# A change to a kernel

A Trainium2 kernel in raw Bass. Each change is traced through the code before it is run; then its result is given, and at the end why.

## The inputs

From the reference program:

~~~python
D_MODEL = 1024
BATCH = 1
SEQ = 1024
DEPTH = 1
DEC_BATCH = 8
DEC_SEQ = 8
PAST_LEN = 8192
PAGE_SIZE = 128
EPS = 1e-6
CONV_W = 4
LRU_WIDTH = D_MODEL
LRU_BLOCKS = 16
LRU_BLOCK = LRU_WIDTH // LRU_BLOCKS
LRU_C = 8.0
GLA_HEADS = 4
GLA_DK = D_MODEL // (2 * GLA_HEADS)
GLA_DV = D_MODEL // GLA_HEADS
GLA_RANK = 16
GLA_TAU = 16.0
GLA_CHUNK = 64
SSD_HEADS = 16
SSD_HEADDIM = D_MODEL // SSD_HEADS
SSD_WIDTH = SSD_HEADS * SSD_HEADDIM
SSD_GROUPS = 2
SSD_STATE = 64
SSD_CHUNK = 64
SSD_CONV_CH = SSD_WIDTH + 2 * SSD_GROUPS * SSD_STATE
MEM_TOKENS = 256
XA_HEADS = 4
XA_HD = D_MODEL // XA_HEADS
D_FF = 256 * (-(-(8 * D_MODEL) // (3 * 256)))
N_BRANCH = 3
IN_SIZES = (LRU_WIDTH, LRU_WIDTH,
            GLA_HEADS * GLA_DK, GLA_HEADS * GLA_DK, GLA_HEADS * GLA_DV, GLA_HEADS * GLA_DV, GLA_RANK,
            SSD_WIDTH, SSD_CONV_CH, SSD_HEADS,
            N_BRANCH * D_MODEL)
N_IN = sum(IN_SIZES)
kernel_name = 'hybrid_lru_gla_ssd_decoder_step'
~~~

The reference program's inputs, by name, type and shape:

~~~text
x_prompt: float32 [1, 1024, 1024]
x_sample: float32 [8, 8, 1024]
mem_prompt: float32 [1, 256, 1024]
state_lru_h: float32 [1, 8, 1024]
state_lru_conv: float32 [1, 8, 3, 1024]
state_gla_S: float32 [1, 8, 4, 128, 256]
state_ssd_h: float32 [1, 8, 16, 64, 64]
state_ssd_conv: float32 [1, 8, 3, 1280]
cache_mem_k: float32 [1, 8, 256, 4, 256]
cache_mem_v: float32 [1, 8, 256, 4, 256]
norm_mix: float32 [1, 1024]
w_in: float32 [1, 1024, 10528]
lru_conv_w: float32 [1, 4, 1024]
lru_conv_b: float32 [1, 1024]
lru_wa: float32 [1, 16, 64, 64]
lru_ba: float32 [1, 1024]
lru_wx: float32 [1, 16, 64, 64]
lru_bx: float32 [1, 1024]
lru_lambda: float32 [1, 1024]
w_lru_out: float32 [1, 1024, 1024]
gla_w_alpha: float32 [1, 16, 512]
gla_b_alpha: float32 [1, 512]
gla_norm: float32 [1, 256]
w_gla_out: float32 [1, 1024, 1024]
ssd_conv_w: float32 [1, 4, 1280]
ssd_conv_b: float32 [1, 1280]
ssd_dt_bias: float32 [1, 16]
ssd_a_log: float32 [1, 16]
ssd_d: float32 [1, 16]
ssd_norm: float32 [1, 1024]
w_ssd_out: float32 [1, 1024, 1024]
w_mix_out: float32 [1, 1024, 1024]
norm_xattn: float32 [1, 1024]
norm_mem: float32 [1, 1024]
w_xq: float32 [1, 1024, 1024]
w_xk: float32 [1, 1024, 1024]
w_xv: float32 [1, 1024, 1024]
w_xo: float32 [1, 1024, 1024]
norm_ffn: float32 [1, 1024]
w_ffn_gate: float32 [1, 1024, 2816]
w_ffn_up: float32 [1, 1024, 2816]
w_ffn_down: float32 [1, 2816, 1024]
norm_final: float32 [1024]
~~~

## The kernel

This version passes the check below. Parts that the changes do not touch are left out, as marked.

~~~python
from contextlib import ExitStack
import concourse.bass as bass
from concourse import mybir
F32 = mybir.dt.float32
F32R = mybir.dt.float32r
ALU = mybir.AluOpType
ACT = mybir.ActivationFunctionType
AX_X = mybir.AxisListType.X
P = 128
D = 1024
DT = D // P
LP = 1024
NB = 8
LS = 8
TS = NB * LS
T = LP + TS
TT = LP // P
# ... lines 18 to 26 left out
XH, XD = 4, 256
# ... lines 28 to 36 left out
R_NMIX, R_NX, R_NFFN, R_NFIN, R_NMEM, R_NSSD, R_GLA, NROW = 40, 41, 42, 43, 44, 45, 46, 47
Q_CONV, Q_CW, Q_CB, QROW = 0, 24, 28, 29
def plan():
    w, jobs = [], ["pk0", "pk1"] + [f"xt{c}" for c in range(TT + 1)]
    def use(tiles, *names):
        jobs.extend(names)
        if len(tiles) == 2 and len(w) % SLOTS == SLOTS - 1:
            tiles = tiles[::-1]
        w.extend((*tile, names[-1]) for tile in tiles)
# ... lines 46 to 49 left out
    for t in range(DT):
        use([("in", C_LX + t * P)], f"lx{t}")
        use([("in", C_LG + t * P)], f"lg{t}")
        jobs.extend([f"lr{t}", f"li{t}"])
    jobs.append("lt")
# ... lines 55 to 57 left out
    for h in range(GH):
        jobs.append(f"ga{h}")
# ... lines 60 to 62 left out
        jobs.append(f"gt{h}")
        for v in range(2):
            use([("in", C_R + h * DV + v * P)], f"gr{h}_{v}")
        jobs.extend(f"go{h}_{c}" for c in range(TT + 1))
    out_jobs(1, "gla_out")
    jobs.append("dtt")
    for t in range(CT):
        use([("in", C_XBC + t * P)], f"sx{t}")
        if t:
            jobs.append(f"st{t - 1}")
    for t in range(DT):
# ... lines 74 to 87 stand in the diff
        if t in (4, 5):
            jobs.append(f"mt{t - 4}")
    for t in range(DT):
        use([("xk", t * P)], f"mk{t}")
        if t == 1:
            jobs.append("xn")
        if t == 6:
            jobs.append("kt0")
    for t in range(DT):
        use([("xv", t * P)], f"mv{t}")
        if t == 1:
            jobs.append("kt1")
        if t == 3:
            jobs.append("vt0")
    jobs.append("vt1")
    for t in range(DT):
        use([("xq", t * P)], f"xq{t}")
    jobs.append("xs0")
    for c in range(TT + 1):
        if c + 1 < TT:
            jobs.append(f"xs{c + 1}")
        if c == TT:
            jobs.append(f"xs{c}")
        jobs.extend([f"xp{c}", f"xv{c}"])
    for t in range(DT):
        use([("xo", t * P)], f"xo{t}")
    jobs.append("fn")
# ... lines 115 to 120 left out
    jobs.extend(f"yt{c}" for c in range(TT + 1))
    return w, jobs
# ... lines 123 to 128 left out
def build(nc, ins, outs, stop=99):
    I, O = ins, outs
    ctx = ExitStack()
    with ctx:
        def sb(name, shape, dt=F32):
            return ctx.enter_context(nc.sbuf_tensor(name, shape, dt))
        def sem(name):
            return ctx.enter_context(nc.semaphore(name))
# ... lines 137 to 140 left out
        HALF = 4 * DT * T
        Hh = at("Hh", [P, DT, T], F32R, 0)
        Hl = at("Hl", [P, DT, T], F32R, HALF)
        Yh = at("Yh", [P, DT, T], F32R, 2 * HALF)
        Yl = at("Yl", [P, DT, T], F32R, 3 * HALF)
# ... lines 146 to 159 left out
        ones = sb("ones", [P, P])
# ... lines 161 to 167 left out
        YT = sb("YT", [P, T // 2])
        rmask = YT[:].bitcast(mybir.dt.bfloat16)
        PV = sb("PV", [P, DT, NROW])
# ... lines 171 to 174 left out
        NSC = sb("NSC", [P, DT])
        LAM = sb("LAM", [P, 4, DT])
        EPSC = sb("EPSC", [P, 1])
        ST = sb("ST", [P, 48])
        def wk(i, n=WT, off=0):
            return WK[:, i * WT + off:i * WT + off + n]
        PS = ctx.enter_context(nc.psum_tensor("PS", [P, 2, 3, 512], F32))
        PM = ctx.enter_context(nc.psum_tensor("PM", [P, 2, 512], F32))
        DTK = wk(7, 288).rearrange("p (s c h) -> p s c h", s=2, c=TT + 1)
        H_ssd = wk(7, 512, 288)
        CBM = wk(7, 256, 800)
        DBC = wk(7, SH, 1056)
        DTB, ALOG = wk(7, SH, 1072), wk(7, SH, 1088)
        DAB = wk(6, 128, D)
# ... lines 189 to 192 left out
        def EC(c):
            return wk(4, 32, D + 48 * (c % 2))
        def WJ(c):
# ... lines 196 to 201 stand in the diff
            if g == 0:
                return Ylf[0:n, :, c * P:c * P + n]
            return wk(6)[0:n, 0:8 * n].rearrange("p (h i) -> p h i", h=8)
# ... lines 205 to 231 left out
        z_scr = nc.dram_tensor("z_scr", ((TT + 1) * P, D), F32, kind="Internal").ap()
# ... lines 233 to 247 left out
        def ready(eng, name):
            n = JOB[name]
            eng.wait_ge(ps_ready[n % 2], n // 2 + 1)
        def read(eng, name):
            n = JOB[name]
            eng.wait_ge(ps_free[n % 2], n // 2 + 1)
        def free_set(eng, name):
            n = JOB[name]
            if n >= 2:
                eng.wait_ge(ps_free[n % 2], n // 2)
        def branch_done(eng, b):
# ... lines 259 to 262 left out
            else:
                eng.wait_ge(S("sy_lo"), 2 * (TT + 1))
        def sum_stored(eng, b, t):
            eng.wait_ge(S(f"m_put{t % 2}"), 16 * (b * DT // 2 + t // 2 + 1))
        def pset(name):
            return PS[:, JOB[name] % 2]
        def done(ins, name):
            ins.then_inc(ps_ready[JOB[name] % 2], 1)
        def freed(ins, name):
            ins.then_inc(ps_free[JOB[name] % 2], 1)
        n_stores = [0]
        sems = {}
        def S(name):
            if name not in sems:
                sems[name] = sem(name)
            return sems[name]
        def seqs(ap):
            return ap[:, LP:T].rearrange("p (b l) -> p b l", b=NB)
        def bc(ap, n):
            return ap.unsqueeze(2).broadcast_to([ap.shape[0], ap.shape[1], n])
        def mid(ap, n):
            return ap.unsqueeze(1).broadcast_to([ap.shape[0], n, ap.shape[1]])
# ... lines 285 to 304 left out
            def link(ins):
                chain[0] += 1
                ins.then_inc(masks, 1)
                pool.wait_ge(masks, chain[0])
# ... lines 309 to 383 left out
        def _(pe):
# ... lines 385 to 409 left out
            def turn(out, in_, n):
                return pe.transpose(out, in_, ident[0:n, 0:n])
# ... lines 412 to 462 left out
            for h in range(GH):
# ... lines 464 to 502 left out
                for c in range(TT + 1):
# ... lines 504 to 506 left out
                    free_set(pe, name)
                    cols = slice(c * P, c * P + n)
                    pe.matmul(pset(name)[0:n, 1, 0:n], KT[:, cols], QT[:, cols], start=True, stop=True)\
                        .then_inc(S("att"), 1)
                    if c < TT:
                        for i in range(2):
# ... lines 513 to 515 left out
                            pe.matmul(PM[:, 0, 0:256] if i == 0 else pset(name)[:, 2, 0:256],
# ... lines 517 to 532 left out
                    else:
# ... lines 534 to 537 left out
                        for b in range(NB):
                            e = h * 24 + 16 + b
                            pe.wait_ge(S("s_upd"), e - 1)
                            pe.matmul(PM[:, 0, 0:256] if b % 2 == 0 else pset(name)[:, 2, 0:256], KEm[:, b, :], V[0:TS, c, :],
# ... lines 542 to 554 left out
            bT, cT = wk(0), wk(1)
            b_tok = wk(2).rearrange("p (c n) -> p c n", c=TT + 1)
            pe.wait_ge(S("dt_in"), 64)
            free_set(pe, "dtt")
            for c in range(TT + 1):
                n = P if c < TT else TS
                mm = turn(pset("dtt")[0:n, 0, c * SH:(c + 1) * SH], wk(6)[0:SH, c * P:c * P + n], SH)
            done(mm, "dtt")
            def turn_tile(name, src):
                free_set(pe, name)
                for c in range(TT + 1):
                    n = P if c < TT else TS
                    mm = turn(pset(name)[0:n, c // 4, (c % 4) * P:(c % 4 + 1) * P], src[:, c * P:c * P + n], P)
                done(mm, name)
            for t in range(CT):
                done(project(f"sx{t}", FIRST_W["in", C_XBC + t * P], Hh, Hl), f"sx{t}")
                if t:
                    pe.wait_ge(S("s_act"), t)
                    turn_tile(f"st{t - 1}", wk(4) if t - 1 < DT else bT)
            for t in range(DT + 1):
# ... lines 575 to 579 left out
                else:
                    free_set(pe, "qt")
                    pe.wait_ge(S("sconv"), CT)
                    for k in range(CT):
                        mm = turn(pset("qt")[0:27, k // 4, (k % 4) * P:(k % 4 + 1) * P], CQ[:, k, :], P)
                    done(mm, "qt")
            def sums(c):
                n = P if c < TT else TS
                cols = slice(c * P, c * P + n)
                le, gt = (m_le, m_gt) if c < TT else (s_le, s_gt)
                da = DTK[0:n, 1, c, :]
                if c == 0:
                    pe.wait_ge(S("s_act"), CT)
                    pe.wait_ge(S("dt_done"), 1)
                    read(pe, f"st{CT - 2}")
# ... lines 595 to 600 stand in the diff
                    pe.matmul(PM[:, 0, 32:48], ones[:], da, start=True, stop=True)
# ... lines 602 to 611 stand in the diff
                name = f"ss{q}"
                pe.wait_ge(S("r"), q + 1)
                free_set(pe, name)
                m = 512 // n
                for i in range(8 // m):
                    mm = pe.matmul(pset(name)[0:n, i, :].rearrange("p (h i) -> p h i", i=n), gt[:],
                                   RM(q)[:, i * m:(i + 1) * m], start=True, stop=True)
                done(mm, name)
            def products(q):
                c, g = divmod(q, 2)
                n = P if c < TT else TS
                cols = slice(c * P, c * P + n)
                name = f"sy{q}"
                pe.wait_ge(S("m"), q + 1)
                pe.wait_ge(S("xdt"), q + 1)
                free_set(pe, name)
                ps = pset(name)
                if c < TT:
                    if q >= 2:
                        read(pe, f"sy{q - 2}")
                    else:
                        pe.wait_ge(S("h_zero"), 1)
                    pe.matmul(ps[0:n, 1, :], cT[64 * g:64 * g + 64, cols], H_ssd[64 * g:64 * g + 64],
                              start=True, stop=True)
                    pe.matmul(ps[64 * g:64 * g + 64, 2, :].rearrange("p (k w) -> p k w", k=4),
                              b_tok[0:n, c, 64 * g:64 * g + 64], XW(q), start=True, stop=True)
                for h in range(8):
                    mm = pe.matmul(ps[0:n, 0, h * HD:(h + 1) * HD], RM(q)[:, h], XDT(q)[:, h // 2, h % 2],
                                   start=True, stop=True)
# ... lines 641 to 661 stand in the diff
                mm = turn(pset("po")[:, 0, k * P:(k + 1) * P], H_ssd[:, k * P:(k + 1) * P], P)
            done(mm, "po")
# ... lines 664 to 669 stand in the diff
                pe.wait_ge(S(f"h_in{b % 2}"), 16 * 2 * (b // 2 + 1))
                free_set(pe, name)
                for k in range(4):
                    mm = turn(pset(name)[:, 0, k * P:(k + 1) * P], wk(0, P, b % 2 * 512 + k * P), P)
                done(mm, name)
            turn_state(0)
            for b in range(NB):
                name = f"ub{b}"
                pe.wait_ge(S("bm"), b + 1)
                free_set(pe, name)
# ... lines 680 to 686 left out
                for g in range(2):
                    mm = pe.matmul(PM[0:TS, g, :], CZ[64 * g:64 * g + 64, b, :],
# ... lines 689 to 691 left out
                read(pe, f"ub{b}")
                free_set(pe, name)
                for k in range(4):
# ... lines 695 to 705 stand in the diff
                return
            def sum_squares(i, k):
                pe.wait_ge(S("nrm_sq"), i * DT + k + 1)
                for c in range(TT + 1):
                    n = P if c < TT else TS
                    mm = pe.matmul(PM[0:n, 0, c:c + 1], wk(4 + k % 2)[:, c * P:c * P + n], ones[:, 0:1],
                                   start=(k == 0 and c == 0), stop=(k == DT - 1), skip_group_check=True)
                mm.then_inc(S("nrm_mm"), 1)
            def spread(i, name):
                pe.wait_ge(S("nrm_rs"), i + 1)
                free_set(pe, name)
                for c in range(TT + 1):
                    n = P if c < TT else TS
                    mm = pe.matmul(pset(name)[:, c // 3, c % 3 * P:c % 3 * P + n],
                                   ST[0:n, c:c + 1].broadcast_to([n, P]), ident[0:n, 0:n], start=True, stop=True)
                done(mm, name)
            def turn_memory(i):
                name = f"mt{i}"
                pe.wait_ge(S("mem_scaled"), 2)
                free_set(pe, name)
                for k in range(DT):
                    mm = turn(pset(name)[:, k // 4, k % 4 * P:(k % 4 + 1) * P], MV[:, i, k * P:(k + 1) * P], P)
                done(mm, name)
            def project_memory(name, w):
                pe.wait_ge(w_split, w + 1)
                free_set(pe, name)
# ... lines 732 to 736 left out
            def turn_kv(name, src, last):
                read(pe, last)
                free_set(pe, name)
                for m in range(2):
                    for t in range(4):
                        mm = turn(pset(name)[:, m, t * P:(t + 1) * P], src[:, t, m * P:(m + 1) * P], P)
# ... lines 743 to 777 left out
            def scores(c):
                name = f"xs{c}"
                free_set(pe, name)
# ... lines 781 to 789 left out
            def turn_probs(c):
# ... lines 791 to 793 left out
                free_set(pe, name)
                for k in range(DT):
                    mm = turn(pset(name)[:, k // 4, k % 4 * P:k % 4 * P + n], Pr(c)[0:n, k * P:(k + 1) * P], n)
                done(mm, name)
            def attend(c):
                name = f"xv{c}"
                read(pe, f"xp{c}")
                free_set(pe, name)
# ... lines 802 to 894 left out
        def _(act):
            chain = [0]
            def link(ins):
                chain[0] += 1
                ins.then_inc(act_chain, 1)
                act.wait_ge(act_chain, chain[0])
# ... lines 901 to 967 left out
            for c in range(TT + 1):
# ... lines 969 to 972 left out
                link(act.activation(wk(5 + c % 2)[0:n, 0:D], wk(3 + c % 2)[0:n, 0:D], ACT.Square,
                                    accum_out=ST[0:n, c:c + 1]))
                act.wait_ge(S("eps"), 1)
                act.activation(ST[0:n, c:c + 1], ST[0:n, c:c + 1], ACT.Sqrt, bias=EPSC[0:n],
                               scale=1.0 / D).then_inc(S("x_std"), 1)
# ... lines 978 to 987 left out
            act.activation(LAM[:, 0], LAM[:, 0], ACT.Exp, scale=-1.0).then_inc(S("lam_exp"), 1)
# ... lines 989 to 991 left out
            for t in range(DT):
# ... lines 993 to 1007 left out
                act.activation(wk(6)[:, 0:T], wk(5)[:, 0:T], ACT.Square).then_inc(S("g_sq"), 1)
                if t == 0:
                    act.wait_ge(S("sc"), 1)
                all_groups(f"lr{t}", wk(2), ACT.Tanh, bias=SC[:, t, 1:2], scale=0.5)
                link(act.activation(wk(3)[:, 0:T], wk(2)[:, 0:T], ACT.Tanh, bias=SC[:, t, 0:1], scale=SC[:, t, 0:1]))
                act.activation(wk(2)[:, 0:T], wk(2)[:, 0:T], ACT.Exp, bias=NSC[:, t:t + 1],
                               scale=NSC[:, t:t + 1]).then_inc(S("a"), 1)
                all_groups(f"li{t}", wk(4), ACT.Tanh, bias=SC[:, t, 2:3], scale=0.5)
                act.wait_ge(S("g_inner"), t + 1)
                act.activation(wk(6)[:, 0:T], wk(6)[:, 0:T], ACT.Tanh, scale=GELU_C).then_inc(S("g_tanh"), 1)
                act.wait_ge(S("u_var"), t + 1)
                act.activation(wk(3)[:, 0:T], wk(3)[:, 0:T], ACT.Sqrt, scale=0.25).then_inc(S("u_mult"), 1)
                act.wait_ge(S("y"), t + 1)
                act.activation(Yh[:, t], wk(5)[:, 0:T], ACT.Copy).then_inc(S("y_hi"), 1)
# ... lines 1022 to 1056 left out
            for h in range(GH):
# ... lines 1058 to 1075 left out
                act.activation(A[3], A[1], ACT.Exp, scale=1.0 / 16).then_inc(S("gl_exp"), 1)
                act.wait_ge(S("gl_d"), h + 1)
                act.activation(A[0], A[0], ACT.Exp, scale=-1.0 / 16).then_inc(S("gl_ed"), 1)
# ... lines 1079 to 1103 left out
                for c in range(TT + 1):
# ... lines 1105 to 1119 left out
                    st = ST[0:n, 24 + q % 2:25 + q % 2]
                    link(act.activation(on(c)[0:n], pset(name)[0:n, 0, 0:DV], ACT.Square, accum_out=st))
                    act.activation(st, st, ACT.Sqrt, bias=EPSC[0:n], scale=1.0 / DV).then_inc(S("g_std"), 1)
# ... lines 1123 to 1126 left out
                for v in range(2):
                    act.activation(Yh[:, 2 * h + v], RS[v], ACT.Copy).then_inc(S("gy_hi"), 1)
            branch_done(act, 1)
            act.dma_start(wk(6)[0:SH, 0:T], dt_scr).then_inc(S("dt_in"), 16)
            act.dma_start(DTB, I["ssd_dt_bias"].broadcast_to([P, SH])).then_inc(S("dt_in"), 16)
            act.dma_start(ALOG, I["ssd_a_log"].broadcast_to([P, SH])).then_inc(S("dt_in"), 16)
            act.dma_start(DBC, I["ssd_d"].broadcast_to([P, SH])).then_inc(S("dt_in"), 16)
# ... lines 1134 to 1141 left out
            act.activation(DT0, DT0, ACT.Exp, scale=-1.0).then_inc(S("dt_exp"), 1)
# ... lines 1143 to 1150 left out
            def copy_turned(name, dst, scale=1.0):
                ready(act, name)
                act.activation(dst[:, 0:8].rearrange("p (a c) n -> p a (c n)", a=2), pset(name)[:, 0:2, :],
                               ACT.Copy, scale=scale)
                freed(act.activation(dst[0:TS, 8], pset(name)[0:TS, 2, 0:P], ACT.Copy, scale=scale), name)
# ... lines 1156 to 1160 left out
            def put_x(t):
                if t < DT:
# ... lines 1163 to 1165 left out
                    copy_turned(f"st{t}", dst, 0.5)
                    put_turned(f"st{t}", dst, x_scr, t, "x_put")
                else:
                    copy_turned(f"st{t}", b_tok)
            for t in range(CT):
# ... lines 1171 to 1182 left out
                act.activation(wk(5)[:, 0:T], wk(4)[:, 0:T], ACT.Tanh, scale=0.5).then_inc(S("s_th"), 1)
            def put_z(t):
# ... lines 1185 to 1188 left out
                put_turned(f"zt{t}", dst, z_scr, t, f"z_put{t % 2}")
            act.wait_ge(S("s_act"), CT)
            act.wait_ge(S("x_put"), 32 * DT)
            for t in range(DT):
# ... lines 1193 to 1196 left out
                for g, (t0, n) in enumerate(GROUPS):
                    ins = act.activation(wk(3 + t % 2)[:, t0:t0 + n], pset(name)[:, g, 0:n], ACT.Tanh, scale=0.5)
# ... lines 1199 to 1203 left out
                tails = [wk(7, 768, 288)[0:27], YT[0:27, 0:512]]
# ... lines 1205 to 1209 left out
                for tail, cols in zip(tails, (slice(0, 768), slice(768, SCC))):
                    store(O["p_ssd_conv"][0, 0, :, cols], tail[0:3])
                    store(O["s_ssd_conv"][0].rearrange("b k f -> (b k) f")[:, cols], tail[3:27])
            put_z(DT - 1)
            for i in range(2):
                act.wait_ge(S(f"z_put{i}"), 32 * 4)
            act.wait_ge(stored, 16 * n_stores[0])
# ... lines 1217 to 1223 stand in the diff
                half = slice(g * 512, (g + 1) * 512)
                act.dma_start(wk(3)[0:n, half], x_scr[c * P:c * P + n, half]).then_inc(S(f"xs_in{g}"), 16)
            def state_in(b):
                src = I["state_ssd_h"][0, b].rearrange("(g k h) p n -> g (h p) k n", g=2, k=4)
                dst = wk(0, 512, b % 2 * 512).rearrange("p (k g n) -> p k g n", k=4, g=2)
                for g in range(2):
                    act.dma_start(dst[:, :, g], src[g]).then_inc(S(f"h_in{b % 2}"), 16)
# ... lines 1231 to 1235 left out
            def exp_sums(c):
                n = P if c < TT else TS
                m = 16 if c < TT else 128
                act.wait_ge(S("sums"), c + 1)
                act.activation(EC(c)[0:n], PM[0:n, 0, 0:32], ACT.Exp)
                act.activation(EL(c), PM[:, 0, 32:32 + m], ACT.Exp).then_inc(S("sc_exp"), 1)
            def exp_decays(q):
                n = P if q < 2 * TT else TS
                name = f"ss{q}"
                m = 512 // n
                ready(act, name)
                for i in range(8 // m):
# ... lines 1248 to 1284 stand in the diff
            n_stores[0] += 2
            state_out(O["p_ssd_h"][0, 0], wk(2, 512), stored)
            SO = [wk(6, 512, 512), wk(4, 512, 512)]
            def copy_state(b):
                name = f"si{b}"
                ready(act, name)
                if b + 2 < NB:
                    state_in(b + 2)
# ... lines 1293 to 1298 left out
            for b in range(NB + 1):
                if b < NB:
                    copy_state(b)
                if b:
                    name = f"uc{b - 1}"
                    ready(act, name)
                    if b >= 3:
                        act.wait_ge(S(f"h_put{(b - 1) % 2}"), 32 * ((b - 1) // 2))
                    freed(act.activation(SO[(b - 1) % 2], pset(name)[:, 0, :], ACT.Copy), name)
                    read(act, name)
                    state_out(O["s_ssd_h"][0, b - 1], SO[(b - 1) % 2], S(f"h_put{(b - 1) % 2}"))
            act.wait_ge(S("si_mm"), NB)
            act.activation(YI[0][0:TS], PM[0:TS, 0, :], ACT.Copy)
            act.activation(YI[1][0:TS], PM[0:TS, 1, :], ACT.Copy).then_inc(S("yi"), 1)
# ... lines 1313 to 1321 stand in the diff
                return
            for t in range(DT - 2, DT):
                sum_stored(act, 2, t)
# ... lines 1325 to 1328 left out
            def load_xt(t):
                cols = slice(t * P, (t + 1) * P)
                act.dma_start(XT[:, t % 2, 0:TT], I["x_prompt"][0, :, cols].rearrange("(c p) f -> p c f", p=P))\
                    .then_inc(S(f"xt_in{t % 2}"), 16)
                act.dma_start(XT[0:TS, t % 2, TT], I["x_sample"].rearrange("b l f -> (b l) f")[:, cols])\
# ... lines 1334 to 1341 left out
            def square(i, k):
                if k >= 2:
                    act.wait_ge(S("nrm_mm"), i * DT + k - 1)
                act.activation(wk(4 + k % 2)[:, 0:T], X[:, k], ACT.Square).then_inc(S("nrm_sq"), 1)
            def roots(i):
                act.wait_ge(S("nrm_mm"), (i + 1) * DT)
                act.activation(ST[:, 0:TT], PM[:, 0, 0:TT], ACT.Sqrt, bias=EPSC[:], scale=1.0 / D)
                act.activation(ST[0:TS, TT:TT + 1], PM[0:TS, 0, TT:TT + 1], ACT.Sqrt, bias=EPSC[0:TS], scale=1.0 / D)\
# ... lines 1350 to 1359 left out
            for t in range(DT):
# ... lines 1361 to 1364 left out
                if t == 1:
                    act.wait_ge(S("mem_in"), 16)
                    for i in range(2):
                        link(act.activation(wk(i)[:, 0:D], MV[:, i], ACT.Square, accum_out=ST[:, 30 + i:31 + i]))
                    act.activation(ST[:, 30:32], ST[:, 30:32], ACT.Sqrt, bias=EPSC[:], scale=1.0 / D)\
# ... lines 1370 to 1411 left out
            def probs(c):
# ... lines 1413 to 1417 left out
                for h in range(XH):
                    ins = act.activation(Pr(c)[0:n, h * M:(h + 1) * M], pset(name)[0:n, h // 2, h % 2 * M:(h % 2 + 1) * M],
                                         ACT.Exp, bias=ST[0:n, 32 + 4 * (c % 2) + h:33 + 4 * (c % 2) + h],
                                         scale=XD ** -0.5,
                                         accum_out=ST[0:n, 40 + 4 * (c % 2) + h:41 + 4 * (c % 2) + h])
# ... lines 1423 to 1492 left out
            for c in range(TT + 1):
# ... lines 1494 to 1498 left out
                freed(act.activation(wk(c % 2)[0:n, 0:D], pset(name)[0:n, 0:2].rearrange("p a c -> p (a c)"), ACT.Copy,
                                     scale=ST[0:n, c:c + 1]), name)
# ... lines 1501 to 1507 left out
        def _(dve):
            chain = [0]
            def link(ins):
                chain[0] += 1
                ins.then_inc(dve_chain, 1)
                dve.wait_ge(dve_chain, chain[0])
            def stt(out, in0, scalar, in1, op0, op1):
                return dve.scalar_tensor_tensor(out=out, in0=in0, scalar=scalar, in1=in1, op0=op0, op1=op1)
            MUL, ADD, SUB = ALU.mult, ALU.add, ALU.subtract
# ... lines 1517 to 1552 left out
            def lo_x(c):
                n = P if c < TT else TS
                dve.wait_ge(S("h_hi"), c + 1)
                dve.tensor_tensor(Hl[:, :, c * P:c * P + n], wk(7)[:, 0:DT * n].rearrange("p (k t) -> p k t", k=DT),
                                  Hh[:, :, c * P:c * P + n].bitcast(F32), SUB).then_inc(S("h_lo"), 1)
# ... lines 1558 to 1593 left out
            dve.tensor_scalar(SC[:, :, 1:3], PV[:, :, R_BA:R_BX + 1], 0.5, None, MUL).then_inc(S("sc"), 1)
# ... lines 1595 to 1599 left out
            for t in range(DT):
# ... lines 1601 to 1609 left out
                stt(TZ, U, 1.0, TZ, ADD, MUL).then_inc(S("u_var"), 1)
# ... lines 1611 to 1623 left out
                stt(G, GP, 0.5, U, MUL, MUL).then_inc(S("y"), 1)
# ... lines 1625 to 1636 left out
            dve.tensor_scalar(LAM[:, 3, 0:GH], PV[:, 0:GH, R_GLA], -1.0, None, MUL).then_inc(S("nb"), 1)
            def chunks(ap, size):
                return ap.rearrange("p (a c) -> p a c", c=size)
            for h in range(GH):
# ... lines 1641 to 1678 left out
                for v in range(2):
                    name = f"gr{h}_{v}"
                    dve.wait_ge(S("gr_th"), 2 * h + v + 1)
                    for g, (t0, n) in enumerate(GROUPS):
                        ins = stt(RS[v][:, t0:t0 + n], RS[v][:, t0:t0 + n], 1.0, pset(name)[:, g, 0:n], ADD, MUL)
                    freed(ins, name)
                    read(dve, name)
                    link(dve.tensor_scalar(RS[v], RS[v], PV[:, 4 + v, R_GLA:R_GLA + 1], 0.5, MUL, MUL))
                read(dve, f"gt{h}")
                dve.tensor_tensor(KEm, mid(KEt[0:TS, 8], NB), bc(seqcol[:], DK), MUL).then_inc(S("kem"), 1)
                def gate_o(c):
# ... lines 1690 to 1693 left out
                    dve.tensor_tensor(r, PM[:, 1, 0:256].rearrange("p (v t) -> p v t", v=2)[:, :, 0:n],
                                      r, MUL).then_inc(S("ymul"), 1)
                def update(e, part, b=None):
# ... lines 1697 to 1699 left out
                    stt(new, old, ST[:, i:i + 1], part, MUL, ADD)\
                        .then_inc(S("s_upd"), 1)
                    dve.wait_ge(S("s_upd"), e + 1)
                for c in range(TT + 1):
# ... lines 1704 to 1709 left out
                    if c < TT:
                        if c:
                            ready(dve, f"go{h}_{c - 1}")
                        update(24 * h + 2 * c, PM[:, 0, 0:256])
                        dve.wait_ge(S("inter"), h * TT + c + 1)
                        update(24 * h + 2 * c + 1, pset(name)[:, 2, 0:256])
                    else:
                        for b in range(NB):
# ... lines 1718 to 1720 left out
                            update(24 * h + 16 + b, PM[:, 0, 0:256] if b % 2 == 0 else pset(name)[:, 2, 0:256], b)
                    dve.wait_ge(S("g_std"), q + 1)
                    st = ST[0:n, 24 + q % 2:25 + q % 2]
                    link(dve.reciprocal(st, st))
                    freed(dve.tensor_scalar(on(c)[0:n], pset(name)[0:n, 0, 0:DV], st, None, MUL), name)
# ... lines 1726 to 1728 left out
                for v in range(2):
                    dve.wait_ge(S("gy_hi"), 2 * h + v + 1)
                    ins = dve.tensor_tensor(Yl[:, 2 * h + v], RS[v], Yh[:, 2 * h + v].bitcast(F32), SUB)
# ... lines 1732 to 1749 left out
            link(stt(dt, tl[2], 2.0, tl[1], MUL, ADD))
# ... lines 1751 to 1760 left out
            for t in range(CT):
                read(dve, f"sx{t}")
                if 1 <= t <= DT:
                    ready(dve, f"st{t - 1}")
# ... lines 1765 to 1769 left out
                ins = stt(wk(4)[:, 0:T], wk(5)[:, 0:T], 1.0, wk(4)[:, 0:T], ADD, MUL)
# ... lines 1771 to 1774 left out
            for t in range(DT):
                name = f"sz{t}"
                dve.wait_ge(S("z_th"), t + 1)
                zt = wk(3 + t % 2)
# ... lines 1779 to 1785 stand in the diff
                return ap.rearrange("p (h d) -> p h d", d=HD)
            def tile_sums(c):
                n = P if c < TT else TS
                le = m_le if c < TT else s_le
# ... lines 1790 to 1796 stand in the diff
                n = P if c < TT else TS
                le = m_le if c < TT else s_le
                dve.tensor_tensor(RM(q), bc(DTK[0:n, 1, c, 8 * g:8 * g + 8], n), mid(le[:], 8), MUL)\
                    .then_inc(S("r"), 1)
            def matrices(q):
                c, g = divmod(q, 2)
                n = P if c < TT else TS
                dve.wait_ge(S("cbm"), c + 1)
                read(dve, f"ss{q}")
                dve.tensor_tensor(RM(q), RM(q), mid(CBM[0:n, g * P:g * P + n], 8), MUL).then_inc(S("m"), 1)
# ... lines 1807 to 1810 left out
            def outputs(q):
                c, g = divmod(q, 2)
                n = P if c < TT else TS
                hs = slice(8 * g, 8 * g + 8)
# ... lines 1815 to 1821 stand in the diff
                if c < TT:
                    kept = mark(dve.tensor_tensor(heads(st), heads(st), bc(EL(c)[64 * g:64 * g + 64, hs], HD), MUL))
                dve.wait_ge(dve_chain, y_state)
                y_sum = mark(dve.tensor_tensor(y, y, ps[0:n, 0, :], ADD))
                if c < TT:
                    dve.wait_ge(dve_chain, kept)
                    freed(dve.tensor_tensor(st, st, ps[64 * g:64 * g + 64, 2, :], ADD), name)
# ... lines 1829 to 1831 left out
                if c < TT:
                    ins.then_inc(S("x_used"), 1)
                    dve.wait_ge(S("x_used"), q + 1)
# ... lines 1835 to 1864 stand in the diff
            ins.then_inc(S("dab"), 1)
            decay_steps(0)
# ... lines 1867 to 1882 stand in the diff
                if b >= 2:
                    ready(dve, f"ub{b - 2}")
                    ready(dve, f"uc{b - 2}")
# ... lines 1886 to 1894 left out
                ready(dve, f"ub{b}")
                freed(dve.tensor_tensor(new, new, pset(f"ub{b}")[:, 0, :], ADD), f"ub{b}")
            q = 2 * TT
# ... lines 1898 to 1912 stand in the diff
                return
            for k in range(DT):
                dve.wait_ge(S("mi_hi"), k + 1)
                dve.tensor_tensor(Hl[:, k], wk(k)[:, 0:T], Hh[:, k].bitcast(F32), SUB).then_inc(S("mi_lo"), 1)
# ... lines 1917 to 1924 left out
            for i in range(2):
# ... lines 1926 to 1929 left out
                for a in range(2):
                    ins = dve.tensor_tensor(wk(7, 512, a * 512).rearrange("p (k m) -> p k m", k=4),
                                            pset(name)[:, a, :].rearrange("p (k m) -> p k m", k=4),
                                            PV[:, 4 * a:4 * a + 4, R_NMEM:R_NMEM + 1].broadcast_to([P, 4, P]), MUL)
# ... lines 1934 to 1938 left out
                dve.tensor_tensor(MNl[:, :, i * P:(i + 1) * P], wk(7, D).rearrange("p (k m) -> p k m", k=DT),
                                  MNh[:, :, i * P:(i + 1) * P].bitcast(F32), SUB).then_inc(S("mem_lo"), 1)
            inverses(0)
            read(dve, "xn")
            for k in range(DT):
# ... lines 1944 to 1946 left out
                link(stt(dst, X[:, k], PV[:, k, R_NX:R_NX + 1], wk(6)[:, 0:T], MUL, MUL))
                link(dve.tensor_copy(Hh[:, k], dst))
                dve.tensor_tensor(Hl[:, k], dst, Hh[:, k].bitcast(F32), SUB).then_inc(S("nrm_lo"), 1)
# ... lines 1950 to 1959 left out
            def probs(c):
                n = P if c < TT else TS
                read(dve, f"xs{c}")
                sums = ST[0:n, 40 + 4 * (c % 2):44 + 4 * (c % 2)]
                link(dve.reciprocal(sums, sums))
                p = Pr(c)[0:n].rearrange("p (h m) -> p h m", h=XH)
                dve.tensor_tensor(p, p, bc(sums, M), MUL).then_inc(S("x_p"), 1)
            def outputs(c):
# ... lines 1968 to 1970 left out
                for a in range(2):
                    cols = slice(c * P, c * P + n)
                    ins = dve.tensor_tensor(Hl[:, 4 * a:4 * a + 4, cols],
                                            pset(name)[:, a, :].rearrange("p (k t) -> p k t", k=4)[:, :, 0:n],
                                            Hh[:, 4 * a:4 * a + 4, cols].bitcast(F32), SUB)
# ... lines 1976 to 2000 left out
            for k in range(DT + 1):
                if k < DT:
                    if k >= 2:
                        dve.wait_ge(S("nrm_lo"), DT + k - 1)
                    stt(wk(4 + k % 2)[:, 0:T], X[:, k], PV[:, k, R_NFFN:R_NFFN + 1], wk(6)[:, 0:T], MUL, MUL)\
# ... lines 2006 to 2010 left out
            def gain(t):
                dve.wait_ge(S("nrm_sq"), 2 * DT + t + 1)
                dve.tensor_scalar(X[:, t], X[:, t], PV[:, t, R_NFIN:R_NFIN + 1], None, MUL).then_inc(S("gained"), 1)
            for c in range(FC + 1):
                for i in range(2 if c < FC else 0):
# ... lines 2016 to 2032 left out
                    dve.tensor_tensor(Fl[:, c % 2, i], h, Fh[:, c % 2, i].bitcast(F32), SUB).then_inc(S("f_lo"), 1)
# ... lines 2034 to 2057 left out
    ins = {name: nc.dram_tensor(f"in_{name}", arrays[f"in_{name}"].shape, F32, kind="ExternalInput").ap()
           for name in _INS}
# ... lines 2060 to 2063 left out
~~~

## The check

Each version is built for the chip and then run in the instruction-level simulator with its race detector on. The run must end, and the outputs must be finite and agree with the reference within bounds. A version can fail by a data race, a semaphore race, a deadlock, NaN or inf, wrong values, a read of memory that it has not written, or a refusal by the build. The simulator fills memory that was never written with NaN and refuses most reads of bytes that still belong to an earlier tile.

## Change 1, to the kernel above

~~~diff
--- before.py
+++ after.py
@@ -74,14 +74,14 @@
         use([("in", C_Z + t * P)], f"sz{t}")
         jobs.append(f"zt{t - 1}" if t else "qt")
     jobs.append(f"zt{DT - 1}")
-    jobs.append("ss0")
+    jobs.extend(["ss0", "ss1"])
     for q in range(2 * TT):
-        jobs.extend([f"sy{q}"] + ([f"ss{q + 1}"] if q + 1 < 2 * TT else []) + [f"sn{q}"])
+        jobs.extend([f"sy{q}"] + ([f"ss{q + 2}"] if q + 2 < 2 * TT else []))
     jobs.extend(["po", "si0"])
     for b in range(NB):
         jobs.extend([f"ub{b}"] + ([f"si{b + 1}"] if b + 1 < NB else []) + [f"uc{b}"])
     q = 2 * TT
-    jobs.extend([f"ss{q}", f"sy{q}", f"ss{q + 1}", f"sn{q}", f"sy{q + 1}", f"sn{q + 1}"])
+    jobs.extend([f"ss{q}", f"ss{q + 1}", f"sy{q}", f"sy{q + 1}"])
     out_jobs(2, "ssd_out")
     for t in range(DT):
         use([("mix", t * P)], f"mx{t}")
@@ -196,6 +196,8 @@
             return wk(4, 16, D + 48 * (c % 2) + 32)
         def EL(c):
             return wk(4, 16, D + 96 + 16 * (c % 2)) if c < TT else wk(3, 128, D)
+        def YZ(q):
+            return wk(4, 512, q % 2 * 512)[0:P if q < 2 * TT else TS]
         def RM(q):
             c, g = divmod(q, 2)
             n = P if c < TT else TS
@@ -595,6 +597,10 @@
                 else:
                     pe.wait_ge(S("sc_exp"), c)
                     pe.wait_ge(S("cbm"), c)
+                def c_dot_b(g):
+                    return pe.matmul(PM[0:n, 0, 160 + g * P:160 + g * P + n], bT[64 * g:64 * g + 64, cols],
+                                     cT[64 * g:64 * g + 64, cols], start=True, stop=True)
+                c_dot_b(0)
                 pe.matmul(PM[0:n, 0, 0:16], le[:], da, start=True, stop=True)
                 pe.matmul(PM[0:n, 0, 16:32], gt[:], da, start=True, stop=True)
                 if c < TT:
@@ -602,10 +608,7 @@
                 else:
                     pe.wait_ge(S("dab"), 1)
                     pe.matmul(PM[:, 0, 32:160], ones[0:n], DAB[0:n], start=True, stop=True)
-                for g in range(2):
-                    mm = pe.matmul(PM[0:n, g, 256:256 + n], bT[64 * g:64 * g + 64, cols], cT[64 * g:64 * g + 64, cols],
-                                   start=True, stop=True)
-                mm.then_inc(S("sums"), 1)
+                c_dot_b(1).then_inc(S("sums"), 1)
             def decays(q):
                 n = P if q < 2 * TT else TS
                 gt = m_gt if q < 2 * TT else s_gt
@@ -641,21 +644,24 @@
                 done(mm, name)
             def turn_y(q):
                 n = P if q < 2 * TT else TS
-                name = f"sn{q}"
                 pe.wait_ge(S("y_norm"), q + 1)
-                free_set(pe, name)
+                if q:
+                    pe.wait_ge(S("sy_lo"), q)
                 for k in range(4):
-                    mm = turn(pset(name)[:, 0, k * P:k * P + n], wk(4)[0:n, 512 + k * P:512 + (k + 1) * P], n)
-                done(mm, name)
+                    mm = turn(PM[:, 1, k * P:k * P + n], YZ(q)[:, k * P:(k + 1) * P], n)
+                mm.then_inc(S("y_turned"), 1)
             sums(0)
             decays(0)
+            decays(1)
             for q in range(2 * TT):
                 if q % 2 == 0:
                     sums(q // 2 + 1)
                 products(q)
-                if q + 1 < 2 * TT:
-                    decays(q + 1)
-                turn_y(q)
+                if q:
+                    turn_y(q - 1)
+                if q + 2 < 2 * TT:
+                    decays(q + 2)
+            turn_y(2 * TT - 1)
             read(pe, f"sy{2 * TT - 1}")
             free_set(pe, "po")
             for k in range(4):
@@ -664,6 +670,7 @@
             pe.wait_ge(S("cz"), 1)
             pe.wait_ge(S("sc_exp"), TT + 1)
             pe.wait_ge(S("cbm"), TT + 1)
+            pe.wait_ge(S("sy_lo"), 2 * TT)
             pe.wait_ge(S("wx2"), 2)
             def turn_state(b):
                 name = f"si{b}"
@@ -695,11 +702,12 @@
                     mm = turn(pset(name)[:, 0, k * P:(k + 1) * P], wk(2, P, b % 2 * 512 + k * P), P)
                 done(mm, name)
             q = 2 * TT
+            pe.wait_ge(S("yi"), 1)
             decays(q)
+            decays(q + 1)
             products(q)
-            decays(q + 1)
+            products(q + 1)
             turn_y(q)
-            products(q + 1)
             turn_y(q + 1)
             out_jobs(2, "ssd_out")
             if stop < 4:
@@ -1217,7 +1225,9 @@
             def load_z(q):
                 c, g = divmod(q, 2)
                 n = P if c < TT else TS
-                act.dma_start(wk(4)[0:n, 0:512], z_scr[c * P:c * P + n, g * 512:(g + 1) * 512]).then_inc(S("z_in"), 16)
+                if q >= 2:
+                    act.wait_ge(S("y_turned"), q - 1)
+                act.dma_start(YZ(q), z_scr[c * P:c * P + n, g * 512:(g + 1) * 512]).then_inc(S(f"z_in{q % 2}"), 16)
             def load_xs(q):
                 c, g = divmod(q, 2)
                 n = P if c < TT else TS
@@ -1248,37 +1258,41 @@
                     ins = act.activation(RM(q)[:, i * m:(i + 1) * m],
                                          pset(name)[0:n, i, :].rearrange("p (h i) -> p h i", i=n), ACT.Exp)
                 freed(ins, name)
-            def square_y(q):
+            def roots_y(q):
                 n = P if q < 2 * TT else TS
                 act.wait_ge(S("y_gated"), q + 1)
                 st = ST[0:n, 28 + q % 2:29 + q % 2]
-                link(act.activation(wk(4)[0:n, 0:512], wk(4)[0:n, 512:1024], ACT.Square, scale=0.5, accum_out=st))
+                link(act.activation(YT[0:n, 0:512], YZ(q), ACT.Square, scale=0.5, accum_out=st))
                 act.activation(st, st, ACT.Sqrt, bias=EPSC[0:n], scale=1.0 / 512).then_inc(S("y_std"), 1)
-                if q + 1 < 2 * (TT + 1):
-                    load_z(q + 1)
             def hi_y(q):
                 c, g = divmod(q, 2)
                 n = P if c < TT else TS
-                read(act, f"sn{q}")
-                act.activation(Yh[:, 4 * g:4 * g + 4, c * P:c * P + n],
-                               YT[:, 0:4 * n].rearrange("p (k t) -> p k t", k=4), ACT.Copy).then_inc(S("sy_hi"), 1)
+                act.wait_ge(S("y_turned"), q + 1)
+                for k in range(4):
+                    ins = act.activation(Yh[:, 4 * g + k, c * P:c * P + n], PM[:, 1, k * P:k * P + n], ACT.Copy,
+                                         scale=PV[:, 4 * g + k, R_NSSD:R_NSSD + 1])
+                ins.then_inc(S("sy_hi"), 1)
             load_z(0)
+            load_z(1)
             load_xs(0)
             load_xs(1)
             exp_sums(0)
             exp_decays(0)
+            exp_decays(1)
             for q in range(2 * TT):
-                if q + 1 < 2 * TT:
-                    exp_decays(q + 1)
+                if q % 2 == 0:
+                    exp_sums(q // 2 + 1)
+                if q:
+                    hi_y(q - 1)
+                    load_z(q + 1)
+                if q + 2 < 2 * TT:
+                    exp_decays(q + 2)
                 act.wait_ge(S("x_used"), q + 1)
                 load_xs(q + 2)
-                square_y(q)
-                if q % 2 == 0:
-                    exp_sums(q // 2 + 1)
-                if q == 2 * TT - 1:
-                    for b in range(2):
-                        state_in(b)
-                hi_y(q)
+                roots_y(q)
+            for b in range(2):
+                state_in(b)
+            hi_y(2 * TT - 1)
             ready(act, "po")
             freed(act.activation(wk(2, 512), pset("po")[:, 0, :], ACT.Copy), "po")
             read(act, "po")
@@ -1313,9 +1327,12 @@
             q = 2 * TT
             exp_decays(q)
             exp_decays(q + 1)
-            square_y(q)
+            for i in range(2):
+                act.wait_ge(S(f"h_put{i}"), 32 * 4)
+            load_z(q + 1)
+            roots_y(q)
+            roots_y(q + 1)
             hi_y(q)
-            square_y(q + 1)
             hi_y(q + 1)
             out_jobs(2)
             if stop < 4:
@@ -1779,7 +1796,7 @@
                 for g, (t0, n) in enumerate(GROUPS):
                     ins = stt(zt[:, t0:t0 + n], zt[:, t0:t0 + n], 1.0, pset(name)[:, g, 0:n], ADD, MUL)
                 freed(ins, name)
-            dve.wait_ge(S("z_in"), 16)
+            dve.wait_ge(S("z_in0"), 16)
             dve.memset(H_ssd, 0.0).then_inc(S("h_zero"), 1)
             dve.wait_ge(S("h_zero"), 1)
             def heads(ap):
@@ -1790,7 +1807,7 @@
                 dve.wait_ge(S("sc_exp"), c + 1)
                 dve.tensor_tensor(WJ(c)[0:n], EC(c)[0:n, 16:32], DTK[0:n, 0, c, :], MUL).then_inc(S("wj"), 1)
                 for g in range(2):
-                    ins = dve.tensor_tensor(CBM[0:n, g * P:g * P + n], PM[0:n, g, 256:256 + n], le[:], MUL)
+                    ins = dve.tensor_tensor(CBM[0:n, g * P:g * P + n], PM[0:n, 0, 160 + g * P:160 + g * P + n], le[:], MUL)
                 ins.then_inc(S("cbm"), 1)
             def decay_steps(q):
                 c, g = divmod(q, 2)
@@ -1815,7 +1832,7 @@
                 name = f"sy{q}"
                 ready(dve, name)
                 ps = pset(name)
-                y = wk(4)[0:n, 512:1024]
+                y = YT[0:n, 0:512]
                 src = ps[0:n, 1, :] if c < TT else YI[g][0:n]
                 y_state = mark(dve.tensor_tensor(heads(y), heads(src), bc(EC(c)[0:n, hs], HD), MUL))
                 st = H_ssd[64 * g:64 * g + 64]
@@ -1835,30 +1852,23 @@
                 else:
                     freed(ins, name)
                     read(dve, name)
-                dve.wait_ge(S("z_in"), 16 * (q + 1))
-                dve.tensor_tensor(y, y, wk(4)[0:n, 0:512], MUL).then_inc(S("y_gated"), 1)
+                dve.wait_ge(S(f"z_in{q % 2}"), 16 * (q // 2 + 1))
+                dve.tensor_tensor(YZ(q), y, YZ(q), MUL).then_inc(S("y_gated"), 1)
             def scale_y(q):
                 n = P if q < 2 * TT else TS
                 dve.wait_ge(S("y_std"), q + 1)
-                y = wk(4)[0:n, 512:1024]
                 sc = ST[0:n, 28 + q % 2:29 + q % 2]
                 link(dve.reciprocal(sc, sc))
-                dve.tensor_scalar(y, y, sc, 0.5, MUL, MUL).then_inc(S("y_norm"), 1)
+                dve.tensor_scalar(YZ(q), YZ(q), sc, 0.5, MUL, MUL).then_inc(S("y_norm"), 1)
             def split_y(q):
                 c, g = divmod(q, 2)
                 n = P if c < TT else TS
-                name = f"sn{q}"
-                ready(dve, name)
-                if q:
-                    dve.wait_ge(S("sy_lo"), q)
-                yt = YT[:, 0:4 * n].rearrange("p (k t) -> p k t", k=4)
-                freed(dve.tensor_tensor(yt, pset(name)[:, 0, :].rearrange("p (k t) -> p k t", k=4)[:, :, 0:n],
-                                        PV[:, 4 * g:4 * g + 4, R_NSSD:R_NSSD + 1].broadcast_to([P, 4, n]), MUL),
-                      name)
                 dve.wait_ge(S("sy_hi"), q + 1)
                 cols = slice(c * P, c * P + n)
-                dve.tensor_tensor(Yl[:, 4 * g:4 * g + 4, cols], yt, Yh[:, 4 * g:4 * g + 4, cols].bitcast(F32),
-                                  SUB).then_inc(S("sy_lo"), 1)
+                for k in range(4 * g, 4 * g + 4):
+                    ins = stt(Yl[:, k, cols], PM[:, 1, k % 4 * P:k % 4 * P + n], PV[:, k, R_NSSD:R_NSSD + 1],
+                              Yh[:, k, cols].bitcast(F32), MUL, SUB)
+                ins.then_inc(S("sy_lo"), 1)
             for b in range(NB):
                 ins = dve.tensor_scalar(DAB[0:TS, b * SH:(b + 1) * SH], DTK[0:TS, 1, TT, :], seqcol[:, b:b + 1],
                                         None, MUL)
@@ -1867,16 +1877,22 @@
             tile_sums(0)
             decay_steps(1)
             matrices(0)
+            matrices(1)
             for q in range(2 * TT):
+                ready(dve, f"sy{q}")
+                if q + 2 < 2 * TT:
+                    decay_steps(q + 2)
+                if q:
+                    dve.wait_ge(S("y_std"), q)
                 outputs(q)
-                if q + 1 < 2 * TT:
-                    matrices(q + 1)
-                scale_y(q)
                 if q % 2 == 0:
                     tile_sums(q // 2 + 1)
                 if q + 2 < 2 * TT:
-                    decay_steps(q + 2)
-                split_y(q)
+                    matrices(q + 2)
+                if q:
+                    split_y(q - 1)
+                scale_y(q)
+            split_y(2 * TT - 1)
             dve.tensor_tensor(CZ, mid(wk(1)[:, LP:T], NB), seqm[:], MUL).then_inc(S("cz"), 1)
             decay_steps(2 * TT)
             for b in range(NB):
@@ -1898,15 +1914,13 @@
             matrices(q)
             dve.wait_ge(S("si_mm"), NB)
             decay_steps(q + 1)
-            for i in range(2):
-                dve.wait_ge(S(f"h_put{i}"), 32 * 4)
+            matrices(q + 1)
             dve.wait_ge(S("yi"), 1)
             outputs(q)
-            matrices(q + 1)
             scale_y(q)
-            split_y(q)
             outputs(q + 1)
             scale_y(q + 1)
+            split_y(q)
             split_y(q + 1)
             out_jobs(2)
             if stop < 4:
~~~

### Trace

1. Hunks in order.
- plan: `ss0`, `ss1` lead, `ss{q+2}` follows `sy{q}`, and the `sn` jobs go. Job parities change.
- New `YZ(q)`: `wk(4)` columns 0:512 or 512:1024.
- PE `sums`: C·B moves to `PM` bank 0, columns 160:416. `c_dot_b(0)` comes first, `c_dot_b(1)` last with `sums`.
- PE `turn_y` writes `PM` bank 1, waits `y_norm` and `sy_lo`, increments new `y_turned`. The loop is reordered.
- PE waits `sy_lo` ≥ 16 before the state phase and `yi` before the tail, which is reordered.
- ACT `load_z` targets `YZ(q)` on `z_in0/1`. `roots_y` dumps into `YT`. `hi_y` reads `PM` bank 1 with a pointer scale. The `h_put` waits move from DVE to ACT.
- DVE waits `z_in0`, `CBM` reads bank 0, `y` becomes `YT[0:n, 0:512]`, `split_y` reads `PM` bank 1, and the loops are reordered.

2. Parity. Let `ss0` have index N. Then `ss1` is N+1, `sy{q}` is N+2+2q and `ss{q+2}` is N+3+2q for q ≤ 13. `sy14` is N+30, `sy15` N+31, `po` N+32. PE issues `products(q)` then `decays(q+2)`, as planned. `free_set` for `sy{q}` (1 ≤ q ≤ 14) means `sy{q-1}` is freed. For `sy0` it means `ss0`, and for `sy15` it means `ss15`. `ps_free` counts grow in order: set N is freed by ACT (`ss0`), then by DVE, and `sy0` cannot be ready before `ss0` is freed. In the tail, `sy16` needs `ss16` and `sy17` needs `ss17`, both freed by `exp_decays`.

3. Does the new state reach `products(q)`? It needs the update from `sy{q-2}`. `read(pe, f"sy{q - 2}")` covers it. For q=15 that is `sy13`, on set N.

4. Deadlock at q=0 and 1.
- PE: `sums(1)` needs `cbm` 1 from `tile_sums(0)`. `products(0)` needs `m` 1. `decays(2)` needs `r` 3, which DVE gives after `ready(sy0)`.
- ACT: `exp_sums(1)`, `exp_decays(2)`, `x_used` 1, `roots_y(0)`.
- DVE: `outputs(0)`, `tile_sums(1)`, `matrices(2)` (needs `ss2` freed), `scale_y(0)`.
- q=1: PE runs `products(1)`, `turn_y(0)` (`y_norm` 1), `decays(3)`. ACT runs `hi_y(0)`, `load_z(2)`, `exp_decays(3)`. DVE runs `matrices(3)`, `split_y(0)`, `scale_y(1)`. `turn_y(1)` at q=2 needs `sy_lo` 1, already given.
No cycle forms. The `xdt` producer is left out.

5. Loads. The loop issues `load_z(2..16)` for q=1..15, and the tail issues `load_z(17)`. `load_z(q)` waits `y_turned` ≥ q−1, so `turn_y(q-2)` has read that slot. One DMA is in flight per semaphore, and `outputs(16)` waits `z_in0` ≥ 16·9: loads 0, 2, …, 16 make nine.

6. Does `YZ(16)` meet `SO`? `load_z(16)` fills columns 0:512, and `SO[1] = wk(4, 512, 512)` is the other half. `load_z(17)` overwrites `SO[1]` after `h_put` ≥ 128, so the stores are finished. `state_out(..., stored)` reads `wk(2)`, which is untouched. `load_z(1)` newly writes columns 512:1024 early, after the `z_put` waits, which cover `put_z(7)` and so the last use of `wk(4)` as `zt`.

7. `YT` sharing. The tails in `YT` are stored before `act.wait_ge(stored, …)`, ahead of `load_z(0)`, and DVE waits `z_in0`. `roots_y(q)` writes `YT` after `y_gated` q+1, when DVE's last read has completed. In the loop, `outputs(q)` waits `y_std` ≥ q, which follows the linked Square. In the tail, `outputs(17)` follows `scale_y(16)`, which waits `y_std` 17. `outputs(16)` follows `scale_y(15)`, which waited 16. Each overwrite is ordered.

8. `PM` bank 1. `hi_y(q)` waits `y_turned`, `split_y(q)` waits `sy_hi`, and `turn_y(q+1)` waits `sy_lo` q+1, so the three engines take turns. The `si_mm` matmuls into `PM[0:TS, g]` follow `sy_lo` 16, and `turn_y(16)` follows `yi`. `Yl` is PM·gain − `Yh`, the same split as before. The `stt` has one PSUM tensor input, and the ACT pointer scale is in SBUF.

9. `RM` reuse.
- `decay_steps(q+2)` writes `RM(q+2)` after `ready(sy{q})`. For odd q this is `wk(6)`, last read by `products(q)`, which is complete.
- Prologue: `decay_steps(1)` and `matrices(1)` use `wk(6)` as before, and `DAB` sits at column D.
- Tail: `RM(17)` is `wk(6)[0:64, 0:512]`, beside `SO[0]` at 512.
- `RM(16)` in `Ylf` columns 1024:1088: `split_y(16)` writes `Yl` there after `turn_y(16)`, which follows `products(17)`.
- `RM(2c)` lies at the columns of chunk c of `Ylf`, whose definition is left out. `split_y(2c)` runs after `products(2c)`, and `split_y(2c+1)` later still.

10. `EC` and `EL` double buffering. `exp_sums(c+1)` now runs at the start of ACT's q=2c and overwrites `EC(c-1)`, which `outputs(2c-1)` reads. ACT at q=2c−1 waited `x_used` 2c and `y_gated` 2c, which close it. `WJ(c+1)` is written by `tile_sums` after `outputs(2c)`. Its readers are left out.

11. `PM` bank 0, readers. `sums(c)` waits `sc_exp` c and `cbm` c, so earlier reads are over. `tile_sums` waits `sc_exp` c+1 after ACT's reads. Columns 160+128+128 = 416 fit in 512. `start=True` clears bits and not data, and no matmul here accumulates.

12. `PM` bank 0, writers. `c_dot_b(0)` uses `bT[0:64]` (rows 0 to 63) and `c_dot_b(1)` uses `bT[64:128]` (rows 64 to 127). These are different row tiles, and formerly they wrote different banks (`PM[0:n, g, …]`). Both now write bank 0, same quadrants. The Trainium skill, "PSUM — Partial Sum Buffer", states that different row tiles cannot access one bank at the same time, that software must synchronise them, and that such writes raise a collision. Is anything between them? Three matmuls lie between: `le[:]`, `gt[:]` and `ones[:]`, each with K=128 for c<8. Each occupies all rows, so it shares rows with both halves. The Trainium skill, "TensorE: Matmul & The Clock Gate", states that matmuls start and end in program order, and describes concurrency for distinct row groups. No semaphore separates the pair, so the separation rests on the full-row matmuls.

13. The last chunk, c=8, n=64. `s_le`, `s_gt` and `ones[0:n]` all have K=64, on rows 0 to 63. The matmul `PM[:, 0, 32:160]` from `ones[0:n]` is followed directly by `c_dot_b(1)` on rows 64 to 127, into bank 0, partitions 0:64. Before the change that neighbour was g=0, same rows, and g=1 went to bank 1. Now no full-row matmul and no wait separates them. `pe.wait_ge(S("dab"), 1)` comes earlier and is not a TensorE completion. The pair is two row tiles writing one bank and quadrant with queue order only.

14. Weighing. Steps 2 to 11 close on printed waits, apart from the left-out `xdt`, `Ylf` and `WJ` lines. The open fault is the bank 0 conflict between row tiles, plain at `sums(8)` and only separated by full-row matmuls for c<8. It is present on every schedule. The forecast is a PSUM bank conflict reported as a data race.

Verdict before the run: it fails with a data race (chance of passing: 45 in 100).

### Result

The version failed with a data race.

~~~text
PsumBankConflict: PSUM bank conflict (core 0): PE WRITE(PM) and the earlier PE WRITE(PM) both use PSUM bank 6, partitions 0-31, and nothing orders them: the earlier instruction is PE instruction #7615 and engine PE is only synchronized with PE instructions through #7596. PSUM collision: two Tensor Engine matmuls from different row tiles (stationary operands at SBUF partitions 0 and 64, tiling mode 64x128) write the same PSUM bank quadrant (partitions 0-127 and 0-127) without ordering. The PE array runs different row tiles of one tiling mode concurrently; on trn2 this is NRT error 1004 (PSUM_COLLISION) at 4 or more fp32 columns per matmul and silently wrong sums at 1-2 columns.
Prior Instruction I-9739 :  PE Matmult wait:S[ps_free1]>=83 out=[dt.float32@PM_set+160:[[1024, 128], [1, 128]]] in=[dt.float32@WK_set+1152:[[9216, 64], [1, 128]], dt.float32@WK_set:[[9216, 64], [1, 128]]] start_tensor_calc=True stop_tensor_calc=True tile_size=(64, 128) tile_position=(0, 0) 
Current Instruction I-9743 :  PE Matmult out=[dt.float32@PM_set+288:[[1024, 128], [1, 128]]] in=[dt.float32@WK_set+590976:[[9216, 64], [1, 128]], dt.float32@WK_set+589824:[[9216, 64], [1, 128]]] start_tensor_calc=True stop_tensor_calc=True tile_size=(64, 128) tile_position=(64, 0)  update:S[sums]++1
~~~

## Trying a fix

Step 12 found the pair: `PM+160` is `c_dot_b(0)` at row 0, `PM+288` is `c_dot_b(1)` at row 64. Width 128 means c<8, so intervening full-row matmuls do not count. A completion wait must precede `c_dot_b(1)`, also covering step 13's 64-row matmuls.

~~~diff
--- before.py
+++ after.py
@@ -605,8 +605,10 @@
                 pe.matmul(PM[0:n, 0, 16:32], gt[:], da, start=True, stop=True)
                 if c < TT:
-                    pe.matmul(PM[:, 0, 32:48], ones[:], da, start=True, stop=True)
+                    mm = pe.matmul(PM[:, 0, 32:48], ones[:], da, start=True, stop=True)
                 else:
                     pe.wait_ge(S("dab"), 1)
-                    pe.matmul(PM[:, 0, 32:160], ones[0:n], DAB[0:n], start=True, stop=True)
+                    mm = pe.matmul(PM[:, 0, 32:160], ones[0:n], DAB[0:n], start=True, stop=True)
+                mm.then_inc(S("sums_low"), 1)
+                pe.wait_ge(S("sums_low"), c + 1)
                 c_dot_b(1).then_inc(S("sums"), 1)
             def decays(q):
~~~

The `ones` matmul is the last before `c_dot_b(1)`, and matmuls complete in order, so its count c+1 closes the earlier bank 0 writes, including `le` and `gt` at c=8. The next chunk's `c_dot_b(0)` already follows `sc_exp` and `cbm`. PE waits only on its own issued work, so no cycle arises. One more semaphore is needed. The chief risk is a hidden fault in the reordered tail or in buffers whose lines are left out. Chance of passing: 81 in 100.

The patched version passed the check.

The run confirms that one completion wait before `c_dot_b(1)` removes the reported conflict and that the check finds no other fault; the patched version was not run on a chip. It cures the fault and keeps the whole change. It gives up any overlap of `c_dot_b(1)` with the matmuls before it. No run tested the `c < TT` and `else` increments separately. The printed code shows no further place to mend.

## Why change 1 failed

The rule that decides the case comes from the message and from the Trainium skill, "PSUM — Partial Sum Buffer": different row tiles of one tiling mode may not write the same 32-partition quadrant of one bank at the same time, and software must synchronise them. The original kernel was protected by `PM[0:n, g, 256:256 + n]`, one bank per group. An overlapping pair would raise a collision on a chip; whether the three full-row matmuls prevent the overlap there was not run.

The trace in hindsight. The forecast of a bank 0 conflict was right, but its weight lay on the wrong pair. Step 12 named the real one, then left it resting on the full-row matmuls; step 14 called the fault plain at `sums(8)`. The wait on `ps_free1` has the form of `read(pe, f"st{CT - 2}")`, which `sums` issues only for `c == 0`, so the report comes from `sums(0)`, and the checker does not count full-row matmuls as ordering. Step 13's pair was not reached. Its outputs span 128 and 64 partitions, so its tiling modes may differ, but `le[:]` and `gt[:]` at c=8 write 64 partitions, as `c_dot_b(1)` does. The patched version orders all three with `sums_low`. Steps 4, 9 and 10 rested on left-out `xdt`, `Ylf` and `WJ` lines; the patched version changes none of them, which settles those doubts for the simulator.

To carry over. When a change moves matmul outputs into a shared PSUM bank, compare the start partitions of their stationary operands. Writes from different row tiles of one tiling mode into the same bank and 32-partition quadrant conflict unless ordered: put a wait on the earlier write's completion or an explicit drain between them, or send them to separate banks; intervening full-row matmuls do not satisfy the checker.
